# A change to a kernel

A Trainium2 kernel in raw Bass. Each change is traced through the code before it is run; then its result is given, and at the end why.

## The inputs

From the reference program:

~~~python
D_MODEL = 1024
BATCH = 1
SEQ = 256
DEPTH = 1
GRID_W = 64
CTX_LEN = 256
NH_M = 4
DQK_M = D_MODEL // 8
DV_M = D_MODEL // 4
MLSTM_CHUNK = 128
NH_D = 8
DH_D = D_MODEL // 16
Q_BLOCK = 128
ROPE_BASE = 10000.0
N_EXPERTS = 32
TOP_K = 4
D_FF = D_MODEL
SWIGLU_LIMIT = 7.0
SWIGLU_ALPHA = 1.702
EXPERT_BLOCK = 128
NORM_EPS = 1e-6
SPLIT_SIZES = (NH_M * DQK_M, NH_M * DQK_M, NH_M * DV_M, 4 * NH_M, NH_M * DV_M,
               NH_D * 2 * DH_D, NH_D * 2 * DH_D, NH_D * 2 * DH_D, D_MODEL, D_MODEL)
IN_COLS = sum(SPLIT_SIZES)
DEPTH_2 = 2
N_META = 16
BLOCK = 128
PAD = BLOCK - N_META
D_RNN = D_MODEL
LRU_BLOCKS = 8
LRU_BS = D_RNN // LRU_BLOCKS
LRU_C = 8.0
CONV_A = 4
N_Q_HEADS = 16
N_KV_HEADS = 2
HEAD_DIM = 64
Q_PER_KV = N_Q_HEADS // N_KV_HEADS
WINDOW = 128
Q_DIM = N_Q_HEADS * HEAD_DIM
KV_DIM = N_KV_HEADS * HEAD_DIM
EVEN_IN = 2 * D_RNN + Q_DIM + 2 * KV_DIM
EVEN_MIX = D_RNN + Q_DIM
D_SSM = 2 * D_MODEL
SSD_HEADDIM = 64
SSD_HEADS = D_SSM // SSD_HEADDIM
def setup_inputs(seed=0):
    out = dict(first_inputs(seed))
    for name, value in second_inputs(seed + 1).items():
        if name != "x":
            out[name + "_2"] = value
    return out
def setup_inputs(seed=0):
    import zlib
    import numpy as np
    out = dict(_drawn_inputs(seed))
    spreads = {}
    factors = {'mlstm_norm_g': 15.088,
     'diff_norm_g': 9.536,
     'router_b': 3.156,
     'exp_b1': 8.0,
     'exp_b2': 37.553,
     'l0_lru_b_a_2': 40.372,
     'l0_lru_b_x_2': 8.0,
     'l0_ffn_conv_b_2': 5.439,
     'l1_ssm_conv_b_2': 7.747,
     'l1_ffn_conv_b_2': 8.0,
     'norm2_g': 2.673}
    for name, (base, spread) in spreads.items():
        noise = np.random.default_rng([zlib.crc32(name.encode()), seed]).standard_normal(out[name].shape)
        drawn = base * np.exp(spread * noise) if base else spread * noise
        out[name] = jnp.asarray(drawn.astype(out[name].dtype))
    for name, factor in factors.items():
        out[name] = (out[name] * factor).astype(out[name].dtype)
    return out
~~~

## The kernel

This version passes the check below. Parts that the changes do not touch are left out, as marked.

~~~python
import math
from contextlib import ExitStack
import concourse.bass as bass
from concourse import mybir
import numpy as np
F32 = mybir.dt.float32
I32 = mybir.dt.int32
U32 = mybir.dt.uint32
ALU = mybir.AluOpType
ACT = mybir.ActivationFunctionType
AX_X = mybir.AxisListType.X
P = 128
D = 1024
KT = D // P
# ... lines 15 to 26 left out
CHUNK, QUAD = 8, 4
CHUNKS, QUADS = GROUPS // CHUNK, GROUPS // QUAD
# ... lines 29 to 40 left out
ITEMS, STARTS = [], []
# ... lines 42 to 49 left out
ITEM_OF = {g: n for n, (_, gs, _, _) in enumerate(ITEMS) for g in gs}
# ... lines 51 to 59 left out
def quad_due(n):
    done = [q for q in range(QUADS) if ITEM_OF[q * QUAD + QUAD - 1] == n - 2]
# ... lines 62 to 78 left out
L = META + T
# ... lines 80 to 82 left out
FT = FF2 // P
DS = 2 * D
ST = DS // P
# ... lines 86 to 91 left out
R = 6
UW = 2048
NL = 2
def layout(items):
    at, out = 0, {}
# ... lines 97 to 116 left out
        at, n = CONST[name]
# ... lines 118 to 173 left out
def pack_params(i):
    out = np.zeros((P, NPARAM), np.float32)
    def put(name, value):
        at, n = PARAM[name]
        out[:, at:at + n] = np.asarray(value).reshape(-1, n)
    both = np.stack([i["c"][0], i["c_ctx"]])
# ... lines 180 to 201 left out
    for n in (0, 1):
        put(f"f{n}_pre", columns(i[f"l{n}_ffn_pre_norm_2"]))
        put(f"f{n}_post", columns(i[f"l{n}_ffn_post_norm_2"]))
        put(f"f{n}_cw", columns(i[f"l{n}_ffn_conv_w_2"]).reshape(P, 3, 2, FT).transpose(0, 1, 3, 2))
        put(f"f{n}_cb", columns(i[f"l{n}_ffn_conv_b_2"]).reshape(P, 2, FT).transpose(0, 2, 1))
# ... lines 207 to 215 left out
def units(w):
    k, n = w.shape
    return w.reshape(k // P, P, n // 256, 256).transpose(2, 1, 0, 3).reshape(n // 256, P, -1)
def deep_units(w, parts):
# ... lines 220 to 225 stand in the diff
def tokens(x):
    return x.reshape(-1, KT, P).transpose(2, 1, 0)
def lay_out(i):
# ... lines 229 to 232 left out
    swap = np.arange(D).reshape(2, 8, HD).transpose(1, 0, 2).reshape(-1)
    w0 = np.concatenate([w0[:, D:2 * D], w0[:, :D], w0[:, 3 * D:], w0[:, 2 * D:3 * D][:, swap]], axis=1)
    wo0 = np.concatenate([i["l0_w_out_2"][:D], i["l0_w_out_2"][D:][swap]], axis=0)
    w1 = i["l1_w_in_2"]
    merge = [units(i["w_branch_a"][0]), units(i["w_branch_b"][0])]
    out = {
        "xT": tokens(i["x"][0]), "ctxT": tokens(i["ctx"][0]), "metaT": tokens(i["meta_tokens_2"]),
        "params": pack_params(i), "consts": constants(),
        "w_ada": i["ada_w"][0].reshape(KT, P, 3, UW).transpose(2, 0, 1, 3).reshape(24, P, UW),
        "w_proj": np.concatenate([units(a) for a in (q, k, v, o, dq, dk, dv)]),
        "w_gates": gates.reshape(KT, P, 16).transpose(1, 0, 2),
        "w_merge": np.concatenate([units(ga), units(gb), np.stack(merge, axis=1).reshape(8, P, -1)]),
        "w_out": units(i["w_out"][0]),
        "w_router": i["router_w"][0].reshape(KT, P, NE).transpose(1, 0, 2),
        "w_e1": i["exp_w1"][0].reshape(NE, KT, P, 2, 4, 2 * P).transpose(0, 1, 2, 4, 3, 5).reshape(NE, KT, P, -1),
        "w_e2": i["exp_w2"][0].reshape(NE, 4, 2, P, D).transpose(0, 1, 3, 2, 4).reshape(NE, 4, P, -1),
        "b1rows": i["exp_b1"][0], "b2rows": i["exp_b2"][0],
        "w_l0": units(w0),
        "w_lru": np.stack([i["l0_lru_w_a_2"], i["l0_lru_w_x_2"]]).transpose(2, 0, 1, 3),
        "w_l0o": deep_units(wo0, 1),
        "w_l1": units(w1[:, :3 * DS]),
        "w_dt": w1[:, 3 * DS:].reshape(KT, P, SH).transpose(1, 0, 2),
        "w_l1o": deep_units(i["l1_w_out_2"], 1),
# ... lines 256 to 268 stand in the diff
    def __call__(self, ins):
        ins.then_inc(self.sem, 1)
        self.n += 1
        self.eng.wait_ge(self.sem, self.n)
class LoopChain:
    def __init__(self, eng, sem, i, per):
        self.eng, self.sem, self.i, self.per, self.n = eng, sem, i, per, 0
# ... lines 276 to 279 left out
    def end(self):
        assert self.n == self.per, self.n
class Count:
    def __init__(self):
        self.unit = self.tile = self.out = self.norm = 0
def program(nc, dram, out):
    with ExitStack() as ctx:
        def sb(name, shape, dt=F32):
            return ctx.enter_context(nc.sbuf_tensor(name, shape, dt))
        sems = {}
        def sem(name):
            if name not in sems:
                sems[name] = ctx.enter_context(nc.semaphore(name))
            return sems[name]
        ring = sb("ring", [P, R, UW])
# ... lines 295 to 298 left out
        arena = sb("arena", [P, ARENA])
        small = sb("small", [P, 512])
        bank = ctx.enter_context(nc.psum_tensor("bank", [P, 8, 512], F32))
# ... lines 302 to 304 left out
        def take(*shape, at=None):
            n = int(np.prod(shape))
            a = Place.at if at is None else at
            if at is None:
                Place.at += n
            Place.top = max(Place.top, a + n)
            assert a + n <= ARENA, (a + n, ARENA)
            v = arena[:, a:a + n]
            if len(shape) == 2:
                v = v.rearrange("p (a b) -> p a b", a=shape[0])
            if len(shape) == 3:
                v = v.rearrange("p (a b c) -> p a b c", a=shape[0], b=shape[1])
            return v
        def prm(name, a=0, n=1):
            at = PARAM[name][0] + a
            return par[:, at:at + n]
        def cst(name, a=0, n=None):
            at, size = CONST[name]
            return con[:, at + a:at + a + (size if n is None else n)]
        ident, ones = cst("ident"), cst("ones")
        def units_of(name, first, last):
            return [(dram[name][n], UW) for n in range(first, last)]
# ... lines 327 to 329 left out
            if i % 2 == 0:
                stream += units_of("w_merge", i // 2, i // 2 + 1)
# ... lines 332 to 339 stand in the diff
        late = 11264
        ES = len(spare) + R + 1
        order, released, used = [], [], 0
        for n in range(NI + 1):
            if n < NI:
                e, groups, first, last = ITEMS[n]
                if first:
# ... lines 347 to 351 left out
            if n > 0:
                e, groups, first, last = ITEMS[n - 1]
                if first:
# ... lines 355 to 362 left out
        for n, unit in enumerate(order):
# ... lines 364 to 372 left out
        def slot_filled(pe, at):
            u = at.unit
            pe.wait_ge(sem(f"filled{u % R}"), 16 * (u // R + 1))
# ... lines 376 to 382 left out
        def tile_out(eng, at, last_in_unit):
            if last_in_unit:
                at.unit += 1
                eng.wait_ge(sem("unit_used"), at.unit)
# ... lines 387 to 402 left out
        def project(pe, at, n_units, rhs, n, first=None, behind=None, a=0):
            for unit in range(n_units):
                s = slot_filled(pe, at)
                for c in range(2):
                    o = out_bank(pe, at)
                    for k in range(KT):
                        if unit == 0 and c == 0 and first is not None:
                            first(k)
                        mm = pe.matmul(o[:, a:n], ring[:, s, k * 256 + c * P:k * 256 + (c + 1) * P], rhs(k),
                                       start=(k == 0), stop=(k == KT - 1))
                    mm.then_inc(sem("tile_done") if c == 0 else sem("unit_used"), 1)
# ... lines 414 to 419 stand in the diff
                for t in range(tiles):
                    o = out_bank(pe, at)
                    for k in range(KT):
                        mm = pe.matmul(o[:, 0:256], lhs(k, t), ring[:, s, k * 256:(k + 1) * 256],
                                       start=(k == 0), stop=(k == KT - 1))
                    mm.then_inc(sem("tile_done") if t < tiles - 1 else sem("unit_used"), 1)
                    if behind is not None:
                        behind(unit * tiles + t)
                at.unit += 1
        def project_deep(pe, at, parts, kt, rhs, n, outs=KT, first=None, done=None, a=0):
            for out in range(outs):
                o = out_bank(pe, at)
                for part in range(parts):
                    s = slot_filled(pe, at)
                    for k in range(kt):
                        if out == 0 and first is not None:
                            first(part * kt + k)
                        mm = pe.matmul(o[:, a:n], ring[:, s, k * P:(k + 1) * P], rhs(part * kt + k),
                                       start=(part == 0 and k == 0), stop=(part == parts - 1 and k == kt - 1))
                    mm.then_inc(sem("unit_used"), 1)
                    at.unit += 1
                if done is not None:
                    done(out)
        def x_turns(u):
            return (2 * u - 2, 2 * u - 1) if 1 <= u <= 6 else ()
        NB_NORM = 5
        def norm_squares(act, src, dst, tiles=KT):
            for k in range(tiles):
                act.activation(dst(k), src(k), ACT.Square).then_inc(sem("squares"), 1)
        def norm_sums(pe, at, sq, n, tiles=KT):
            for k in range(tiles):
                pe.wait_ge(sem("squares"), at.norm + k + 1)
                mm = pe.matmul(bank[:, NB_NORM, 0:n], ones, sq(k), start=(k == 0), stop=(k == tiles - 1))
            at.norm += tiles
            mm.then_inc(sem("norm_sum"), 1)
        def norm_root(act, at, dst, n, width, a=0):
            at.norm += 1
            act.wait_ge(sem("norm_sum"), at.norm)
            act.activation(dst, bank[:, NB_NORM, a:n], ACT.Sqrt, bias=cst("eps"), scale=1.0 / width)\
               .then_inc(sem("norm_root"), 1)
        def norm_inverse(dve, at, chain, rs):
            at.norm += 1
            dve.wait_ge(sem("norm_root"), at.norm)
# ... lines 463 to 551 left out
        Place.at = 30720
# ... lines 553 to 570 left out
        assert Place.at <= ARENA
        rs2 = small[:, 0:T]
        pgT = small[:, T:2 * T]
        order_i = sb("order_i", [P, NE], I32)
        topi = sb("topi", [P, TT, 8], U32)
        most_i = sb("most_i", [P, 1], I32)
# ... lines 577 to 582 stand in the diff
        ga = take(KT, L)
        xr = take(KT, L + 3)
        xc = take(KT, L)
# ... lines 586 to 588 left out
        q0 = take(KT, T)
# ... lines 590 to 595 left out
        th = sqb
        Place.at = second
        up = take(2, 2, L + 2)
# ... lines 599 to 604 stand in the diff
        xt = take(3, DS)
        dtr = take(L)
        csr = take(L)
# ... lines 608 to 610 left out
        strips = Place.at
# ... lines 612 to 617 left out
        assert strips + 4 * (2 * L + 3) <= strips + (2 + DECAYS) * SEG[2]
# ... lines 619 to 640 left out
        def _(sp):
            def fill(n, src, width):
                if n >= R:
                    sp.wait_ge(sem("unit_used"), n - R + 1)
                sp.dma_start(ring[:, n % R, 0:width], src).then_inc(sem(f"filled{n % R}"), 16)
# ... lines 646 to 652 left out
            for n, (at, j) in enumerate(order):
# ... lines 654 to 664 left out
                else:
                    sp.wait_ge(sem("unit_used"), MOE0 - (MOE0 - 1 - (s - len(spare))) % R)
# ... lines 667 to 671 left out
            with sp.If(most > 0):
                sp.wait_ge(sem("w2_item"), NI)
                sp.nop().then_inc(sem("more_used"), R)
                with sp.Fori(0, MORE) as b:
                    with sp.Fori(0, NE) as r:
                        e = sp.value_load(order_i[0:1, bass.ds(r, 1)], min_val=0, max_val=NE - 1)
                        for j in range(EU):
                            sp.wait_ge(sem("more_used"), (b * NE + r) * EU + (j + 1))
                            name, c = ("w_e1", j) if j < KT else ("w_e2", j - KT)
                            sp.dma_start(ring[:, j % R, :], dram[name][bass.ds(e, 1), c, :, :].rearrange("a p n -> (a p) n"))\
                              .then_inc(sem(f"expert_filled{j % R}"), 16)
                sp.wait_ge(sem("more_used"), R + MORE * NE * EU)
# ... lines 684 to 697 left out
        def _(act):
# ... lines 699 to 701 left out
            act.activation(cact[:, :, :], prm("c", 0, 16).unsqueeze(2).to_broadcast([P, 16, 16]), ACT.Silu).then_inc(sem("c_ready"), 1)
            act.wait_ge(sem("x_loaded"), 32)
            for k in range(KT):
                act.activation(sq.rearrange("p a (b c) -> p (a b) c", c=512)[:, k, 0:T], xT[:, k, :], ACT.Square)
                act.activation(sq.rearrange("p a (b c) -> p (a b) c", c=512)[:, k, T:2 * T], ctxT[:, k, :],
                               ACT.Square).then_inc(sem("squares"), 1)
            act.wait_ge(sem("ones_loaded"), 16)
            norm_root(act, at, rs, 512, D)
            act.wait_ge(sem("unit_used"), KT)
# ... lines 711 to 754 left out
            for i in range(8):
# ... lines 756 to 762 left out
                if i == 3:
                    act.wait_ge(sem("unit_used"), at.unit)
# ... lines 765 to 817 left out
            def sqrt_table():
                act.activation(lamc[:, 6:7], cst("eps"), ACT.Sqrt)
            act.activation(fin_w[:, :], fin_w2[:, :], ACT.Sqrt)
            act.wait_ge(sem("merged"), 1)
            for k in range(KT):
                tile_taken(act, at, k % 2 == 1)
                act.activation(sq2[:, k, :], xT[:, k, :], ACT.Square)
                act.activation(u2T[:, k, :], xT[:, k, :], ACT.Copy, scale=A2[:, k:k + 1]).then_inc(sem("squares"), 1)
            at.norm += 1
            act.wait_ge(sem("norm_sum"), at.norm)
            act.activation(rsc[:, :], bank[:, NB_NORM, 0:TT], ACT.Sqrt, bias=cst("eps"), scale=1.0 / D)\
               .then_inc(sem("norm_root"), 1)
# ... lines 830 to 917 left out
            with act.If(most > 0):
                more_barrier(act, 1)
                with act.Fori(0, MORE) as b:
                    with act.Fori(0, NE) as r:
# ... lines 922 to 930 left out
                        act.wait_ge(sem("more_used"), i * EU + (R + KT))
# ... lines 932 to 936 left out
                        act.wait_ge(sem("more_used"), i * EU + (R + EU))
# ... lines 938 to 948 left out
            def first_tiles():
                for k in range(KT):
                    act.wait_ge(sem("x2_ready"), k + 1)
                    act.activation(ym[:, k, META:], xT[:, k, :], ACT.Copy, scale=fin_g[:, k:k + 1]).then_inc(sem("ug_ready"), 1)
                    act.activation(sqb[:, k, META:], xT[:, k, :], ACT.Square, scale=fin_w[:, k:k + 1]).then_inc(sem("squares"), 1)
                at.h += KT
                at.norm += 1
                act.wait_ge(sem("norm_sum"), at.norm)
                act.activation(rsb[:, 0:META], bank[:, NB_NORM, 0:META], ACT.Sqrt, bias=cst("eps"), scale=1.0 / D)
                act.activation(rsb[:, META:], bank[:, NB_NORM, META:L], ACT.Sqrt, bias=cst("eps2"), scale=1.0 / D)\
                   .then_inc(sem("norm_root"), 1)
                at.norm += 1
                act.wait_ge(sem("norm_sum"), at.norm)
                act.activation(rs2, bank[:, 4, 0:T], ACT.Sqrt, bias=cst("eps"), scale=1.0 / D).then_inc(sem("norm_root"), 1)
            def pre_tiles(g, a=0):
                for k in range(KT):
                    act.wait_ge(sem("h_ready"), at.h + k + 1)
                    act.activation(ym[:, k, a:], hT[:, k, a:], ACT.Copy, scale=prm(g, k)).then_inc(sem("ug_ready"), 1)
                    act.activation(sqb[:, k, a:], hT[:, k, a:], ACT.Square).then_inc(sem("squares"), 1)
                at.h += KT
                norm_root(act, at, rsb[:, a:], L, D, a)
            def result_tiles(parts, g, a=0):
                sqrt_table()
                for k in range(KT):
                    for _ in range(parts - 1):
                        at.unit += 1
                    o, free = tile_out(act, at, True)
# ... lines 976 to 981 stand in the diff
                    if j >= 2:
                        act.wait_ge(sem("ffn_conv"), at.ffn + j - 1)
# ... lines 984 to 989 left out
                    if j >= 1:
                        ffn_gelu(j - 1, a2)
                ffn_gelu(FT - 1, a2)
                at.ffn += FT
            def ffn_gelu(j, a):
                act.wait_ge(sem("ffn_conv"), at.ffn + j + 1)
# ... lines 996 to 1042 left out
            def swa_exp(i):
# ... lines 1044 to 1049 left out
                act.activation(ssk[:, b, 0:n], snm[:, b, 0:n], ACT.Exp, bias=prm("sinks", i)).then_inc(sem("swa_exp"), 1)
# ... lines 1051 to 1067 left out
            for j in range(10):
# ... lines 1069 to 1071 left out
                if j < 8:
                    o, free = tile_out(act, at, j % 2 == 1)
                    act.activation(q0[:, j, 0:T], o[:, 0:T], ACT.Copy)
# ... lines 1075 to 1078 left out
                    swa_result(j - 2)
                if j >= 1:
                    swa_copy(2 * j - 1)
# ... lines 1082 to 1088 stand in the diff
                act.activation(zs[:, n, LATE:], zs[:, n, LATE:], ACT.Silu)
            act.wait_ge(sem("dt_step"), 2)
            act.activation(acl[0:SH, 0:1], prm("a_log")[0:SH, :], ACT.Exp)
            chain(act.activation(dt1[0:SH, :], dtr[0:SH, :], ACT.Abs))
            act.activation(dt1[0:SH, :], dt1[0:SH, :], ACT.Exp, scale=-1.0).then_inc(sem("dt_step"), 1)
            for n in range(2, ST):
                o, free = tile_out(act, at, n % 2 == 1)
                act.activation(zs[:, n, LATE:], o[:, LATE:L], ACT.Silu).then_inc(free, 1)
# ... lines 1097 to 1119 left out
            def ssm_square(n):
                act.wait_ge(sem("ssm_gated"), n + 1)
                act.activation(xb[:, n, LATE:], zs[:, n, LATE:], ACT.Square).then_inc(sem("squares"), 1)
# ... lines 1123 to 1133 left out
            sqrt_table()
            for n in range(ST - 3, ST):
                ssm_square(n)
            act.wait_ge(sem("group_step"), 1)
            act.activation(rs8g[:, LATE:], bank[:, 1, LATE:L], ACT.Sqrt, bias=cst("eps"), scale=1.0 / (DS // SG))\
# ... lines 1139 to 1145 stand in the diff
            chain = Chain(dve, sem("dve_chain"))
            dve.wait_ge(sem("par_loaded"), 16)
            norm_inverse(dve, at, chain, rs)
            def modulation(g, b):
# ... lines 1150 to 1152 left out
                bias = prm("ada_b", 16 * g, 16).rearrange("p (q c) -> p q c", q=4)
# ... lines 1154 to 1157 left out
            for j in range(2):
                chain(dve.scalar_tensor_tensor(out=A1[:, j, :], in0=mod[:, 8:16, j], scalar=1.0,
                                               in1=prm("norm1_g", 0, 8), op0=ALU.add, op1=ALU.mult))
# ... lines 1161 to 1251 left out
            dve.wait_ge(sem("squares"), 2 * KT)
# ... lines 1253 to 1394 left out
            step = Steps()
# ... lines 1396 to 1481 left out
            chain(dve.tensor_tensor(ym[:, :, 0:META], meta, prm("l0_pre", 0, 8).unsqueeze(2).to_broadcast([P, KT, META]), ALU.mult))
            chain(dve.tensor_tensor(sqb[:, :, 0:META], meta, meta, ALU.mult))
# ... lines 1484 to 1488 left out
            def scaled_tile(dst, last_in_unit, a):
                o, free = tile_out(dve, at, last_in_unit)
                dve.tensor_tensor(dst, o[:, a:L], rsb[:, a:], ALU.mult).then_inc(free, 1)
            def pre_norm(dst, a=0, a0=0):
                norm_inverse(dve, at, chain, rsb[:, a:])
                scaled_tile(dst(0), False, max(a, a0))
                for k in range(KT):
# ... lines 1496 to 1505 stand in the diff
                        dve.tensor_tensor(hT[:, k - 1, a:], hT[:, k - 1, a:], ym[:, k - 1, a:], ALU.add)\
                           .then_inc(sem("h_ready"), 1)
                at.post += KT
            def conv(dst, src, w, b, taps, last, a=0):
                chain(dve.tensor_scalar(dst, src[:, a:L], w(0), b, ALU.mult, ALU.add))
                for k in range(1, taps):
                    ins = dve.scalar_tensor_tensor(out=dst, in0=src[:, a + k:k + L], scalar=w(k), in1=dst,
                                                   op0=ALU.mult, op1=ALU.add)
                    if k < taps - 1 or last is None:
# ... lines 1515 to 1520 stand in the diff
                pre_norm(lambda c: up[:, 0, c, 2 + a:], a)
                def gated(j):
                    dve.wait_ge(sem("ffn_gelu"), at.ffn + j + 1)
                    dve.tensor_tensor(actF[:, j, a2:], gl[:, j % 2, a2:], cv[:, j % 2, 1, a2:], ALU.mult)\
                       .then_inc(sem("ffn_act"), 1)
                for j in range(FT):
                    for c in range(2):
# ... lines 1528 to 1532 left out
                        i = 2 * j + c
                        conv(cv[:, j % 2, c, a2:], up[:, j % 2, c, :], lambda k: prm(f"f{n}_cw", k * 44 + i),
# ... lines 1535 to 1542 stand in the diff
            chain(dve.memset(xr[:, :, 0:3], 0.0))
            pre_norm(lambda c: xr[:, c, 3:])
            for n in range(8):
# ... lines 1546 to 1550 left out
                conv(xc[:, n, :], xr[:, n, :], lambda k: prm("lru_cw", k * 8 + n), prm("lru_cb", n), 4, sem("xc_ready"))
# ... lines 1552 to 1555 left out
            chain(dve.tensor_scalar(lru2[:, :], prm("lru_lam", 0, 8), -1.0, 0.0, ALU.mult, ALU.max))
# ... lines 1557 to 1610 left out
            for k in range(KT):
                dve.scalar_tensor_tensor(out=xT[:, k, :], in0=xT[:, k, :], scalar=prm("final_g", k),
                                         in1=rs2, op0=ALU.mult, op1=ALU.mult).then_inc(sem("h_ready"), 1)
# ... lines 1614 to 1622 stand in the diff
            dve.wait_ge(sem("dt_step"), 1)
            dve.tensor_scalar(dtr[0:SH, :], bank[0:SH, 4, 0:L], prm("dt_bias")[0:SH, :], None, ALU.add)\
               .then_inc(sem("dt_step"), 1)
# ... lines 1626 to 1633 left out
            dve.tensor_tensor(diag[0:SH, :, :], csr[0:SH, T:L].unsqueeze(1).to_broadcast([SH, SH, META]),
                              ident[0:SH, 0:SH].unsqueeze(2).to_broadcast([SH, SH, META]), ALU.mult)\
# ... lines 1636 to 1669 left out
            def ssm_clamp(h):
# ... lines 1671 to 1673 left out
                dve.tensor_tensor(dec[:, h % DECAYS, 0:288].rearrange("p (a b) -> p a b", a=2),
                                  bank[:, ROW_BANKS[h % 4], 0:288].rearrange("p (a b) -> p a b", a=2),
                                  csp[:, :, h:h + 1].to_broadcast([P, 2, 144]), ALU.min).then_inc(sem("ssm_clamped"), 1)
# ... lines 1677 to 1699 left out
            ssm_result(ST - 1)
            dve.wait_ge(sem("group_step"), 2)
            dve.reciprocal(rs8g[:, LATE:], rs8g[:, LATE:]).then_inc(sem("group_step"), 1)
            for n in range(ST):
                g = n // 2
                dve.wait_ge(sem("group_spread"), g + 1)
                dve.scalar_tensor_tensor(out=zs[:, n, LATE:], in0=zs[:, n, LATE:], scalar=prm("gnorm", n),
                                         in1=bank[:, g % 6, LATE:L], op0=ALU.mult, op1=ALU.mult).then_inc(sem("zs_ready"), 1)
            for k in range(KT):
# ... lines 1709 to 1717 stand in the diff
            pool.dma_start(wg[:, :, :], dram["w_gates"]).then_inc(sem("con_loaded"), 16)
            pool.dma_start(con[:, FIRST:], dram["consts"][:, FIRST:]).then_inc(sem("con_loaded"), 16)
            pool.dma_start(wr[:, :, :], dram["w_router"]).then_inc(sem("con_loaded"), 16)
# ... lines 1721 to 1728 left out
            pool.wait_ge(sem("norm_root"), 2)
# ... lines 1730 to 1736 left out
                pool.tensor_tensor(xc[:, n, :], xc[:, n, :], ig[:, n, :], ALU.mult).then_inc(sem("lru_gated"), 1)
            for n in range(8):
# ... lines 1739 to 1758 stand in the diff
            def ada_unit(k, b):
                s = slot_filled(pe, at)
                for q in range(4):
                    mm = pe.matmul(bank[q * 32:(q + 1) * 32, b, :],
                                   cact[:, 2 * k:2 * k + 2, :],
                                   ring[:, s, q * 512:(q + 1) * 512], start=(k == 0), stop=(k == KT - 1))
                mm.then_inc(sem("unit_used"), 1)
                at.unit += 1
# ... lines 1767 to 1771 left out
            squares = sq.rearrange("p a (b c) -> p (a b) c", c=512)
            for n in range(KT):
# ... lines 1774 to 1776 left out
                for k in (2 * n - 4, 2 * n - 3) if 2 <= n <= 5 else ():
                    pe.wait_ge(sem("squares"), k + 1)
                    mm = pe.matmul(bank[:, NB_NORM, :], ones, squares[:, k, :], start=(k == 0), stop=(k == KT - 1))
                if n == 5:
                    mm.then_inc(sem("norm_sum"), 1)
# ... lines 1782 to 1790 left out
            project(pe, at, 2, u_lat, T, first=lambda k: pe.wait_ge(sem("u_ready"), k + 1))
# ... lines 1792 to 1835 left out
            def gate_tile(n):
# ... lines 1837 to 1844 left out
                mm.then_inc(sem("tile_done") if n % 2 == 0 else sem("unit_used"), 1)
# ... lines 1846 to 1875 left out
            for k in range(KT):
                pe.wait_ge(sem("squares"), at.norm + k + 1)
# ... lines 1878 to 1886 left out
            pe.matmul(bank[:, 4, 0:2], ones, lamc[:, 0:2], start=True, stop=True).then_inc(sem("lambda_step"), 1)
# ... lines 1888 to 1920 left out
            for k in range(KT):
                pe.wait_ge(sem("squares"), at.norm + k + 1)
# ... lines 1923 to 1932 left out
            for p in range(4):
                project(pe, at, 1, lambda k: aout[:, k, :], T)
                project(pe, at, 1, lambda k: bout[:, k, :], T, first=lambda k: pe.wait_ge(sem("bout_normed"), k + 1))
            pe.wait_ge(sem("merged"), 1)
            def x_routed(k):
                pe.wait_ge(sem("squares"), at.norm + k + 1)
# ... lines 1939 to 1941 left out
                if k == KT - 1:
                    mm.then_inc(sem("norm_sum"), 1)
# ... lines 1944 to 1956 left out
            pe.wait_ge(sem("norm_root"), 2)
# ... lines 1958 to 2033 left out
            def unit(e, j, first):
# ... lines 2035 to 2038 left out
            def w1_step(n, k):
                e, groups, first, last = ITEMS[n]
# ... lines 2041 to 2056 left out
            def w2(n):
                e, groups, first, last = ITEMS[n]
# ... lines 2059 to 2135 left out
            with pe.If(most > 0):
                more_barrier(pe, 1)
                with pe.Fori(0, MORE) as b:
                    with pe.Fori(0, NE) as r:
                        i = b * NE + r
                        def more_unit(j):
                            pe.wait_ge(sem(f"expert_filled{j % R}"), i * (16 * (EU // R)) + 16 * (fills[j % R] + j // R + 1))
# ... lines 2143 to 2187 left out
            at.unit = TAIL0
            def ub_k(k):
                return ub[:, k, :]
            def ub_first(k):
                pe.wait_ge(sem("ub_ready"), at.ub + k + 1)
            def row_sum(k):
                pe.wait_ge(sem("squares"), at.norm + k + 1)
                a = at.a
                mm = pe.matmul(bank[:, NB_NORM, a:L], ones, sqb[:, k, a:], start=(k == 0), stop=(k == KT - 1))
# ... lines 2197 to 2211 stand in the diff
                    pe.wait_ge(sem("ug_ready"), at.ub + k + 1)
                    if k >= 2:
                        row_sum(k - 2)
                s = slot_filled(pe, at)
                for c in range(2):
                    o = out_bank(pe, at)
                    for k in range(KT):
                        if c == 0:
                            unscaled(k)
                        mm = pe.matmul(o[:, a:L], ring[:, s, k * 256 + c * P:k * 256 + (c + 1) * P], ym[:, k, a:],
                                       start=(k == 0), stop=(k == KT - 1))
                    mm.then_inc(sem("tile_done") if c == 0 else sem("unit_used"), 1)
# ... lines 2224 to 2226 left out
                at.unit += 1
            def ffn(a=0, a2=0):
                pre_unit(a)
                project(pe, at, FT - 1, lambda k: ub[:, k, a:], L, first=ub_first, a=a)
# ... lines 2231 to 2239 stand in the diff
                    pe.wait_ge(sem("lru_gate_read"), n - 1)
                b = 2 * (n % 2)
# ... lines 2242 to 2246 left out
            for k in range(KT):
                mm = pe.matmul(bank[:, 4, 0:T], fin_inv[:, k:k + 1].to_broadcast([P, P]), sqb[:, k, META:],
                               start=(k == 0), stop=(k == KT - 1))
            mm.then_inc(sem("norm_sum"), 1)
            pe.wait_ge(sem("lru_loaded"), 16)
            project(pe, at, 3, ub_k, L, first=ub_first, behind=lambda c: lru_gates(c - 1) if c >= 1 else None)
            at.ub += KT
# ... lines 2254 to 2264 left out
            mm.then_inc(sem("unit_used"), 1)
            at.unit += 1
            def q_tile(j):
# ... lines 2268 to 2272 left out
                mm.then_inc(sem("tile_done") if j % 2 == 0 else sem("unit_used"), 1)
# ... lines 2274 to 2342 left out
            pe.matmul(bank[0:META, 3, :], ones[0:SH, 0:META], diag[0:SH, :, :], start=True, stop=True).then_inc(sem("dt_step"), 1)
# ... lines 2344 to 2390 left out
            def group_sum(n):
                pe.wait_ge(sem("squares"), at.norm + n + 1)
# ... lines 2393 to 2439 left out
        chain(dve.scalar_tensor_tensor(out=q, in0=q, scalar=1.0 / n, in1=e, op0=ALU.add, op1=ALU.mult))
    chain(dve.scalar_tensor_tensor(out=q, in0=q, scalar=1.0, in1=s, op0=ALU.add, op1=ALU.mult))
# ... lines 2442 to 2454 left out
~~~

## The check

Each version is built for the chip and then run in the instruction-level simulator with its race detector on. The run must end, and the outputs must be finite and agree with the reference within bounds. A version can fail by a data race, a semaphore race, a deadlock, NaN or inf, wrong values, a read of memory that it has not written, or a refusal by the build. The simulator fills memory that was never written with NaN and refuses most reads of bytes that still belong to an earlier tile.

## Change 1, to the kernel above

~~~diff
--- before.py
+++ after.py
@@ -220,6 +220,10 @@
     k, n = w.shape
     kt = k // P // parts
     return w.reshape(parts, kt, P, n // P, P).transpose(3, 0, 2, 1, 4).reshape(n // P * parts, P, kt * P)
+def pair_units(w):
+    k, n = w.shape
+    blocks = w.reshape(k // (2 * P), 2, P, n // (2 * P), 2, P).transpose(3, 4, 1, 2, 0, 5).reshape(n // (2 * P), 2, 2, P, -1)
+    return np.stack([blocks[:, 1, 0], blocks[:, 0, 0], blocks[:, 0, 1], blocks[:, 1, 1]], axis=1).reshape(n // (2 * P) * 4, P, -1)
 def interleave(w):
     k, n = w.shape
     return w.reshape(k, 2, n // 256, P).transpose(0, 2, 1, 3).reshape(k, n)
@@ -256,13 +260,15 @@
     }
     for n in (0, 1):
         out[f"w_up{n}"] = units(interleave(i[f"l{n}_ffn_w_up_2"]))
-        out[f"w_down{n}"] = deep_units(i[f"l{n}_ffn_w_down_2"], 2)
+        out[f"w_down{n}"] = pair_units(i[f"l{n}_ffn_w_down_2"])
     return {name: np.ascontiguousarray(a) for name, a in out.items()}
 ARENA = 31744
 LATE, LAST = META - 2, META
 LAST_PHASE = 5
 DECAYS = 6
 MERGE0 = (56, 48, 80)
+PAIRS = FT // 2
+SEVEN_BANKS = ((0, 1, 2), (3, 4, 5))
 class Chain:
     def __init__(self, eng, sem):
         self.eng, self.sem, self.n = eng, sem, 0
@@ -332,8 +338,9 @@
         stream += units_of("w_merge", 4, 16) + units_of("w_out", 0, 4)
         MOE0 = len(stream)
         EU = 12
-        tail = []
+        tail, first_unit = [], {}
         for name in ("w_l0", "w_l0o", "w_up0", "w_down0", "w_l1", "w_l1o", "w_up1", "w_down1"):
+            first_unit[name] = MOE0 + len(tail)
             tail += [(dram[name][n], dram[name].shape[2]) for n in range(dram[name].shape[0])]
         TAIL0 = MOE0
         spare = [9216, 15360, 17408, 19456, 21504, 26624, 28672]
@@ -414,6 +421,58 @@
                     if behind is not None:
                         behind(2 * unit + c)
                 at.unit += 1
+        def weight_sum(n, i):
+            w = even[:, i, :] if n % 2 == 0 else odd1 if i == 0 else odd[:, i - 1, :]
+            return w.rearrange("p (q m) -> p q m", m=P)
+        def ring_block(s):
+            return ring[:, s, 0:PAIRS * P].rearrange("p (q m) -> p q m", m=P)
+        def halves(x, j, l, a):
+            h = (L - a) // 2
+            return x.rearrange("p (q j) t -> p q j t", j=2)[:, :, j, a + l * h:a + (l + 1) * h]
+        def project_pairs(pe, at, a, act0, sum0):
+            h = (L - a) // 2
+            b11, b21, b22 = halves(actF, 0, 0, a), halves(actF, 1, 0, a), halves(actF, 1, 1, a)
+            for o in range(KT // 2):
+                n = at.pair
+                low, mid, high = SEVEN_BANKS[n % 2]
+                a11, a12, a22 = [ring_block((at.unit + i) % R) for i in (1, 2, 3)]
+                def filled(i):
+                    pe.wait_ge(sem(f"filled{(at.unit + i) % R}"), 16 * ((at.unit + i) // R + 1))
+                def product(b, part, w, x, qs, act=None):
+                    for q in qs:
+                        if act is not None:
+                            pe.wait_ge(sem("ffn_act"), act0 + 2 * q + act)
+                        mm = pe.matmul(bank[:, b, part * h:(part + 1) * h], w[:, q, :], x[:, q, 0:h],
+                                       start=(q == 0), stop=(q == PAIRS - 1))
+                    return mm
+                every, rest = range(PAIRS), range(PAIRS)
+                if n >= 2:
+                    pe.wait_ge(sem("pair_step"), 2 * n - 2)
+                filled(1)
+                if o == 0:
+                    rest = range(PAIRS - 1, PAIRS)
+                    product(low, 0, a11, b11, range(PAIRS - 1), 1)
+                    pe.wait_ge(sem("down_sums"), 4 * n + 2)
+                    pe.wait_ge(sem("act_sums"), sum0 + PAIRS // 2)
+                    product(mid, 1, weight_sum(n, 0), asum[:, 0], range(PAIRS - 1))
+                    filled(3)
+                    product(high, 1, a22, asum[:, 3], range(PAIRS - 1))
+                pe.wait_ge(sem("down_sums"), 4 * n + 3)
+                product(low, 0, a11, b11, rest, 1 if o == 0 else None).then_inc(sem("unit_used"), 1)
+                filled(2)
+                product(low, 1, a12, b21, every, 2 if o == 0 else None).then_inc(sem("unit_used"), 1)
+                pe.wait_ge(sem("down_sums"), 4 * n + 4)
+                if o == 0:
+                    pe.wait_ge(sem("act_sums"), sum0 + PAIRS // 2 + 1)
+                product(low, 2, weight_sum(n, 1), asum[:, 1], every[0:1]).then_inc(sem("unit_used"), 1)
+                product(low, 2, weight_sum(n, 1), asum[:, 1], every[1:]).then_inc(sem("pair_banks"), 1)
+                product(mid, 1, weight_sum(n, 0), asum[:, 0], rest)
+                product(mid, 0, weight_sum(n, 2), asum[:, 2], every).then_inc(sem("pair_banks"), 1)
+                filled(3)
+                product(high, 1, a22, asum[:, 3], rest)
+                product(high, 0, weight_sum(n, 3), b22, every).then_inc(sem("unit_used"), 1)
+                at.unit += 4
+                at.pair += 1
         def project_tokens(pe, at, n_units, lhs, tiles, behind=None):
             for unit in range(n_units):
                 s = slot_filled(pe, at)
@@ -577,6 +636,7 @@
         Place.at = 0
         ub = take(KT, L)
         sqb = take(KT, L)
+        ym_at = Place.at
         ym = take(KT, L)
         rsb = take(L)
         second = Place.at
@@ -599,6 +659,11 @@
         cv = take(2, 2, L)
         gl = take(2, L)
         actF = take(FT, L)
+        asum = take(4, PAIRS, L // 2)
+        even = take(4, PAIRS * P)
+        odd = take(3, PAIRS * P)
+        odd1 = take(PAIRS * P, at=second)
+        assert PAIRS * P <= 2 * 2 * (L + 2) + 2 * 2 * L
         Place.at = second
         zs = take(ST, L)
         xb = take(CT, L)
@@ -976,6 +1041,22 @@
                     act.activation(sqb[:, k, a:], o[:, a:L], ACT.Square).then_inc(sem("squares"), 1)
                     act.activation(ym[:, k, a:], o[:, a:L], ACT.Copy, scale=prm(g, k)).then_inc(free, 1)
                 norm_root(act, at, rsb[:, a:], L, D, a)
+            at.pair = 0
+            def pair_tiles(a):
+                h = (L - a) // 2
+                for o in range(KT // 2):
+                    low = SEVEN_BANKS[at.pair % 2][0]
+                    act.wait_ge(sem("pair_banks"), 2 * at.pair + 1)
+                    act.activation(ym[:, 2 * o, a:].rearrange("p (l t) -> p l t", l=2),
+                                   bank[:, low, 0:h].unsqueeze(1).to_broadcast([P, 2, h]), ACT.Copy).then_inc(sem("pair_step"), 1)
+                    if o == 0:
+                        sqrt_table()
+                    at.pair += 1
+                    act.wait_ge(sem("pair_step"), 2 * at.pair)
+                    for k in (2 * o, 2 * o + 1):
+                        act.activation(sqb[:, k, a:], ym[:, k, a:], ACT.Square).then_inc(sem("squares"), 1)
+                at.unit += 2 * KT
+                norm_root(act, at, rsb[:, a:], L, D, a)
             def ffn(n, a=0, a2=0):
                 pre_tiles(f"f{n}_pre", a)
                 for j in range(FT):
@@ -1082,7 +1163,7 @@
             swa_result(8)
             result_tiles(1, "l0_post")
             ffn(0)
-            result_tiles(2, "f0_post")
+            pair_tiles(0)
             pre_tiles("l1_pre")
             for n in range(2):
                 tile_taken(act, at, n == 1)
@@ -1139,7 +1220,7 @@
                .then_inc(sem("group_step"), 1)
             result_tiles(1, "l1_post", LATE)
             ffn(1, LATE, LAST)
-            result_tiles(2, "f1_post", LAST)
+            pair_tiles(LAST)
         @block.vector
         def _(dve):
             at = Count()
@@ -1496,10 +1577,13 @@
                     dve.tensor_tensor(ub[:, k, a:], ym[:, k, a:], rsb[:, a:], ALU.mult).then_inc(sem("ub_ready"), 1)
                 scaled_tile(dst(1), True, max(a, a0))
             at.post = 0
-            def post_norm(a=0):
+            def post_norm(a=0, g=None):
                 norm_inverse(dve, at, chain, rsb[:, a:])
                 for k in range(KT + 1):
-                    if k < KT:
+                    if k < KT and g is not None:
+                        dve.scalar_tensor_tensor(out=ym[:, k, a:], in0=ym[:, k, a:], scalar=prm(g, k), in1=rsb[:, a:],
+                                                 op0=ALU.mult, op1=ALU.mult).then_inc(sem("post_scaled"), 1)
+                    elif k < KT:
                         dve.tensor_tensor(ym[:, k, a:], ym[:, k, a:], rsb[:, a:], ALU.mult).then_inc(sem("post_scaled"), 1)
                     if k > 0:
                         dve.wait_ge(sem("post_scaled"), at.post + k)
@@ -1515,6 +1599,53 @@
                         chain(ins)
                     else:
                         ins.then_inc(last, 1)
+            at.pair = at.sums = 0
+            def act_sums(q0, q1, a):
+                h = (L - a) // 2
+                b11, b12, b21, b22 = [halves(actF, j, l, a)[:, q0:q1] for j in range(2) for l in range(2)]
+                t1, t2, t3, t4 = [asum[:, i, q0:q1, 0:h] for i in range(4)]
+                dve.wait_ge(sem("ffn_act"), at.ffn + 2 * q1)
+                chain(dve.tensor_tensor(t1, b12, b11, ALU.subtract))
+                dve.tensor_tensor(t3, b22, b12, ALU.subtract)
+                chain(dve.tensor_tensor(t2, b22, t1, ALU.subtract))
+                dve.tensor_tensor(t4, b21, t2, ALU.subtract).then_inc(sem("act_sums"), 1)
+            def down_sum(n, unit, i):
+                a21, a11, a12, a22 = [ring_block((unit + c) % R) for c in range(4)]
+                for c in ((0, 1), (3,), (), (2,))[i]:
+                    dve.wait_ge(sem(f"filled{(unit + c) % R}"), 16 * ((unit + c) // R + 1))
+                if i >= 2:
+                    dve.wait_ge(sem("down_sums"), 4 * n + i)
+                if i == 0:
+                    ins = dve.tensor_tensor(weight_sum(n, 2), a11, a21, ALU.subtract)
+                elif i == 1:
+                    ins = dve.tensor_tensor(weight_sum(n, 0), a21, a22, ALU.add)
+                elif i == 2:
+                    ins = dve.tensor_tensor(weight_sum(n, 1), weight_sum(n, 0), a11, ALU.subtract)
+                else:
+                    ins = dve.tensor_tensor(weight_sum(n, 3), a12, weight_sum(n, 1), ALU.subtract)
+                ins.then_inc(sem("down_sums"), 1)
+            def pair_tiles(a):
+                h = (L - a) // 2
+                for o in range(KT // 2):
+                    n, at.pair = at.pair, at.pair + 1
+                    low, mid, high = SEVEN_BANKS[n % 2]
+                    v = ym[:, 2 * o:2 * o + 2, a:].rearrange("p c (l t) -> p c l t", l=2)
+                    start = ym_at + 2 * o * L + a + h
+                    inner = arena[:, start:start + 2 * (L - h)].rearrange("p (x t) -> p x t", x=2)[:, :, 0:h]
+                    if o < KT // 2 - 1:
+                        down_sum(n + 1, at.unit + 4, 0)
+                    dve.wait_ge(sem("pair_step"), 2 * n + 1)
+                    chain(dve.tensor_tensor(v[:, 0], v[:, 0], bank[:, low, h:3 * h].rearrange("p (x t) -> p x t", x=2), ALU.add))
+                    if o < KT // 2 - 1:
+                        for i in (1, 2, 3):
+                            down_sum(n + 1, at.unit + 4, i)
+                    dve.wait_ge(sem("pair_banks"), 2 * n + 2)
+                    chain(dve.tensor_tensor(v[:, 1, 0], v[:, 0, 1], bank[:, mid, 0:h], ALU.add))
+                    chain(dve.tensor_tensor(v[:, :, 1], inner, bank[:, mid, h:2 * h].unsqueeze(1).to_broadcast([P, 2, h]), ALU.add))
+                    at.unit += 4
+                    dve.wait_ge(sem("unit_used"), at.unit)
+                    dve.tensor_tensor(inner, inner, bank[:, high, 0:2 * h].rearrange("p (x t) -> p x t", x=2), ALU.add)\
+                       .then_inc(sem("pair_step"), 1)
             def ffn(n, a=0, a2=0):
                 at0 = at.out
                 chain(dve.memset(up[:, :, :, 0:2], 0.0))
@@ -1535,8 +1666,20 @@
                              prm(f"f{n}_cb", i), 3, sem("ffn_conv") if c == 1 else None, a2)
                     if j >= 1:
                         gated(j - 1)
+                    if j >= 4 and j % 4 == 0:
+                        act_sums(j // 2 - 2, j // 2, a2)
+                    down = first_unit[f"w_down{n}"]
+                    if j == FT - 4:
+                        down_sum(at.pair, down, 0)
+                    if j == FT - 2:
+                        down_sum(at.pair, down, 1)
+                    if j == FT - 1:
+                        down_sum(at.pair, down, 2)
                 gated(FT - 1)
+                act_sums(PAIRS - 1, PAIRS, a2)
+                down_sum(at.pair, down, 3)
                 at.ffn += FT
+                pair_tiles(a2)
             at.ffn = 0
             at.unit = TAIL0
             at0 = at.out
@@ -1614,9 +1757,7 @@
             dve.wait_ge(sem("h_ready"), KT)
             post_norm()
             ffn(0)
-            at.unit += 2 * KT
-            at.out += KT
-            post_norm()
+            post_norm(0, "f0_post")
             chain(dve.memset(xp[:, :, 0:3], 0.0))
             chain(dve.memset(csr[:, :], 0.0))
             pre_norm(lambda c: zs[:, c, LATE:], 0, LATE)
@@ -1709,9 +1850,7 @@
                 tile_skip(at, True)
             post_norm(LATE)
             ffn(1, LATE, LAST)
-            at.unit += 2 * KT
-            at.out += KT
-            post_norm(LAST)
+            post_norm(LAST, "f1_post")
         @block.gpsimd
         def _(pool):
             pool.wait_ge(sem("unit_used"), 4)
@@ -1739,20 +1878,22 @@
                 pool.wait_ge(sem("lru_scanned"), n + 1)
                 pool.wait_ge(sem("lru_gelu"), n + 1)
                 pool.tensor_tensor(mix[:, n, :], ga[:, n, :], ig[:, n, :], ALU.mult).then_inc(sem("lru_mixed"), 1)
-            def add_squares(step, done, a=0):
-                for k in range(1, KT - 1):
+            def add_squares(added, done, a=0, direct=1):
+                for k in range(1, KT - direct):
                     pool.wait_ge(sem("squares"), done + k + 1)
                     pool.tensor_tensor(sqb[:, 0, a:], sqb[:, 0, a:], sqb[:, k, a:], ALU.add).then_inc(sem("square_part"), 1)
-                    pool.wait_ge(sem("square_part"), (KT - 2) * step + k)
+                    added += 1
+                    pool.wait_ge(sem("square_part"), added)
                 pool.nop().then_inc(sem("square_sum"), 1)
-            add_squares(0, 5 * KT)
-            add_squares(1, 7 * KT)
+                return added
+            added = add_squares(0, 5 * KT)
+            added = add_squares(added, 7 * KT, 0, 2)
             phase(pool, 5)
             for n in range(ST):
                 pool.wait_ge(sem("ssm_y_read"), n + 1)
                 pool.tensor_tensor(zs[:, n, LATE:], zs[:, n, LATE:], xb[:, n, LATE:], ALU.mult).then_inc(sem("ssm_gated"), 1)
-            add_squares(2, 9 * KT + ST, LATE)
-            add_squares(3, 11 * KT + ST, LAST)
+            added = add_squares(added, 9 * KT + ST, LATE)
+            add_squares(added, 11 * KT + ST, LAST, 2)
         @block.tensor
         def _(pe):
             at = Count()
@@ -2197,15 +2338,16 @@
                 if k == KT - 1:
                     mm.then_inc(sem("norm_sum"), 1)
                     at.norm += KT
-            def result_sum(out):
+            def result_sum(out, direct=1):
                 if out == KT - 1:
                     a = at.a
                     at.post += 1
                     pe.wait_ge(sem("square_sum"), at.post)
                     pe.matmul(bank[:, NB_NORM, a:L], ones, sqb[:, 0, a:], start=True, stop=False)
-                    pe.wait_ge(sem("squares"), at.norm + KT)
-                    pe.matmul(bank[:, NB_NORM, a:L], ones, sqb[:, KT - 1, a:], start=False, stop=True)\
-                      .then_inc(sem("norm_sum"), 1)
+                    for k in range(KT - direct, KT):
+                        pe.wait_ge(sem("squares"), at.norm + k + 1)
+                        mm = pe.matmul(bank[:, NB_NORM, a:L], ones, sqb[:, k, a:], start=False, stop=(k == KT - 1))
+                    mm.then_inc(sem("norm_sum"), 1)
                     at.norm += KT
             def pre_unit(a=0):
                 def unscaled(k):
@@ -2231,9 +2373,10 @@
                 at.ub += KT
                 at.ffn += FT
                 at.a = a2
-                project_deep(pe, at, 2, FT // 2, lambda k: actF[:, k, a2:], L, done=result_sum, a=a2,
-                             first=lambda k: pe.wait_ge(sem("ffn_act"), at.ffn - FT + k + 1))
-            at.ub = at.ffn = at.a = at.post = 0
+                project_pairs(pe, at, a2, at.ffn - FT, at.sums)
+                at.sums += PAIRS // 2 + 1
+                result_sum(KT - 1, 2)
+            at.ub = at.ffn = at.a = at.post = at.pair = at.sums = 0
             def lru_gates(n):
                 pe.wait_ge(sem("xc_ready"), n + 1)
                 if n >= 2:
~~~

### Trace

1. Hunks in order.
 - `pair_units`: new host layout for `w_down0/1`, four blocks per output pair. `PAIRS = FT // 2`, `SEVEN_BANKS = ((0,1,2),(3,4,5))`.
 - `first_unit`: start index of each tail weight.
 - `weight_sum`, `ring_block`, `halves`, `project_pairs`: PE products in banks 0 to 5; semaphores `pair_step`, `down_sums`, `act_sums`, `pair_banks`, `unit_used`, `ffn_act`.
 - Arena: `asum`, `even`, `odd`, and `odd1` at `second`.
 - ACT `pair_tiles`: low bank into `ym`, squares into `sqb`.
 - DVE: `post_norm` with a gain, `act_sums`, `down_sum`, `pair_tiles`; the unit and out skips are removed.
 - Pool `add_squares`: `direct`, running count.
 - PE `result_sum`: `direct`, called once with 2 after the pairs.

2. Layout. The stride 44 in `prm(f"f{n}_cw", k * 44 + i)` gives FT = 22, so PAIRS = 11. The reshape gives (11,2,128,4,2,128), and the transpose gives (pair, output half, input half, P, q, m). The stack is A21, A11, A12, A22: 16 units of 1408 columns. The old layout also gave 8*2 units of 11*128 columns. Counts and width agree.

3. Algebra. The weight sums are S1 = A21+A22 (slot 0), S2 = S1-A11 (1), S3 = A11-A21 (2), S4 = A12-S2 (3). The activation sums are t1 = B12-B11, t2 = B22-t1, t3 = B22-B12, t4 = B21-t2. Low holds A11B11, A12B21, S2t2; mid holds S3t3, S1t1; high holds S4B22, A22t4. ACT copies P1 to both halves of tile 0. DVE then forms C11 and U2, next U3 = U2+P7, next U2+P5 and C22 = U3+P5, and finally adds the two high parts. `inner` starts at a+h and steps L-h, so it names (tile 0, half 1) and (tile 1, half 0). Adding S4B22 and A22t4 there gives C12 and C21. The algebra is right, and t4 has the sign that addition needs.

4. Sizes. With a=0, h=136 and 3h=408; with a=16, h=128. Both stay below 512 fp32, so each output keeps to one bank. `asum` is 4*11*136 = 5984 columns. `odd1` takes 1408 columns of `up` (1096) and `cv` (1088). Does its first write, in DVE `pair_tiles` o=0, hit a live `cv`? `act_sums(PAIRS - 1, PAIRS, a2)` waits `ffn_act` to at.ffn+22, so all gates have read it, and those waited for all gelus. Closed. Lines 553 to 570 are left out, so what else lies above 30720 cannot be compared with the end of `odd`.

5. Ring slots. For a pair with base u, PE increments `unit_used` four times. The first follows `down_sums` 4n+3, so the DVE reads of A21 are over. The second follows A11's product and sums. The third comes after `down_sums` 4n+4, so A12 is free. The last is behind both high products, so A22 is free. Closed.

6. Could the early `down_sum` deadlock? At j=18 it needs units down and down+1; the latter's fill waits `unit_used` at down-4, or 18 of 22 up units. At j=20 down+3 needs down-2, or 20 up units. DVE has reached those tiles. In `pair_tiles`, sum 1 of the next pair needs u+7, thus `unit_used` u+2, which PE reaches without DVE's later steps. No cycle.

7. Counts. `act_sums` runs at j=4,8,12,16,20 and once at the end: 6, matching `PAIRS // 2 + 1`. The fifth covers q 8 and 9 and waits for 20 gates; `gated(19)` has been issued. `pair_step` alternates ACT 2n+1, DVE 2n+2. PE at n=2 waits for 2, so pair 0 is fully read. Pool's first call adds 6 and the second 5; the running `added` covers both.

8. Accumulation groups. In pair 0, low part 0, mid part 1 and high part 1 stay open in three different banks. Each gets its q=10 before the other part of its bank starts. The Trainium skill's PSUM page says a `first_mm` matmul clears the written-bits of the whole bank in the written quadrants; no open group is cut. Closed.

9. Banks against other users. `lru_gates` uses 0 to 3 beside an ordinary `project`, and the group spread uses 0 to 5. The exact output banks are in left-out lines 387 to 402, so overlap of banks 0 to 5 with the last up tiles is not decided here. Bank 5, however, is printed: `NB_NORM = 5`, and `SEVEN_BANKS[1][2]` is also 5.

10. Is bank 5 read before the norm sum takes it? The last pair of the first FFN is n=3, so high = 5. DVE's last step at o=3 is `dve.tensor_tensor(inner, inner, bank[:, high, 0:2 * h]...)`, after `unit_used`, and only its completion raises `pair_step` to 8.
 PE, having issued pair 3, enters `result_sum(KT - 1, 2)`: `pe.wait_ge(sem("square_sum"), at.post)`, then `pe.matmul(bank[:, NB_NORM, a:L], ones, sqb[:, 0, a:], start=True, stop=False)`. This writes columns 0:272 of bank 5, exactly 0:2h.

11. Does `square_sum` imply that the DVE read is over? Pool runs `range(1, KT - direct)` with direct=2, so k=1..5, with the last wait at done+6. Squares 0..5 come from ACT o=0,1,2; the last two need `pair_step` 6, meaning pair 2. Nothing in that chain reaches pair 3. The waits on squares k=6 and 7, which do require `pair_step` 8, stand after the start matmul. PE's other waits at pair 3 are `pair_step` 4, the fills and `down_sums` up to 16; all precede the bank-5 read in DVE's program. The read and the overwrite are therefore unordered.

12. Can timing hide it? After `pair_step` 6, Pool needs two squares and its last additions before `square_sum`. DVE must wait for both squares, ACT's next copy, then do three chained additions before reading high. Provided that PE has finished pair 3, the norm matmul can well come first, replacing S4B22 and A22t4. The same skill page says a TensorE write beside a VectorE read in one bank and quadrant is a collision. The second FFN repeats it with n=7, bank 5, columns 16:272 against 0:256.

13. Remaining places. DVE's `post_norm` scales `ym` after `norm_root`, which follows all squares, so it does not overtake ACT. All engines stop counting outputs for the down projection: ACT and DVE drop KT, and PE no longer calls `out_bank`. ACT and DVE add 16 units, PE 4*4. Closed.

14. Ranking. Arithmetic, ring and counts hold. The fault is the unordered write of bank 5 by the first norm matmul against DVE's read of the last pair's high bank, present in both FFNs. Wrong values would be its consequence, but with the race detector on, the data race is expected to be reported first.

Verdict before the run: it fails with a data race (chance of passing: 6 in 100).

### Result

The version failed with a data race.

~~~text
PsumBankConflict: PSUM bank conflict (core 0): DVE READ(bank) and the earlier PE WRITE(bank) both use PSUM bank 5, partitions 0-31, and nothing orders them: the earlier instruction is PE instruction #6635 and engine DVE is only synchronized with PE instructions through #6634.
Prior Instruction I-18621 :  PE Matmult wait:S[square_sum]>=2 out=[dt.float32@bank_set+2560:[[4096, 128], [1, 272]]] in=[dt.float32@arena_set+2176:[[31744, 128], [1, 272]], dt.float32@con_set+128:[[3670, 128], [1, 128]]] start_tensor_calc=True stop_tensor_calc=False tile_size=(128, 128) tile_position=(0, 0) 
Current Instruction I-8627 : DVE TensorTensor wait:S[unit_used]>=127 out=[dt.float32@arena_set+6120:[[31744, 128], [1, 272]]] in=[dt.float32@arena_set+6120:[[31744, 128], [1, 272]], dt.float32@bank_set+2560:[[4096, 128], [1, 272]]] op=AluOpType.add  update:S[pair_step]++1
~~~

## Trying a fix

Steps 10 and 11 found this fault: PE #6635, waiting only for `square_sum` 2, writes bank 5 columns 0:272 while DVE I-8627 reads them. A repair can order PE after `pair_step` 8; one wait before `result_sum(KT - 1, 2)` serves both FFNs and leaves the bank plan alone.

~~~diff
--- before.py
+++ after.py
@@ -2376,4 +2376,5 @@
                 project_pairs(pe, at, a2, at.ffn - FT, at.sums)
                 at.sums += PAIRS // 2 + 1
+                pe.wait_ge(sem("pair_step"), 2 * at.pair)
                 result_sum(KT - 1, 2)
             at.ub = at.ffn = at.a = at.post = at.pair = at.sums = 0
~~~

After the pairs `at.pair` is 4, then 8 in the second FFN, so the wait asks for 8 and 16, which only DVE's last high-bank addition raises. That addition needs nothing from the norm matmul, so no cycle arises. The main remaining risk is a fault hidden behind this one in the second FFN or later: output banks in left-out lines, arena overlap, or a value bound. Chance of passing: 85 in 100.

The patched version passed the check.

The pass confirms that the wait on `pair_step` removes the conflict and that no second fault lay behind it in the check; the patched version was not run on a chip. It cures the fault. It gives up the overlap of the start matmul with the last pair's final additions. Awaiting squares k = 7 before the start matmul in `result_sum` would give the same order.

## Why change 1 failed

The rule that decides the case is that a matmul into a PSUM bank must be ordered against every access that another engine makes to the same bank and partitions; here it must come after the last read of what the bank holds. A semaphore that stands for an earlier part of the work, here the additions up to square 5, does not give that order. The rule comes from the code's missing order and from the check's bank conflict.

In the kernel before the change the start matmul also wrote bank 5, but `project_deep` took its output from `out_bank`, whose lines are left out, so its banks likely kept clear of the norm bank.

On a chip (not run) the same bytes can be lost, and the Trainium skill's PSUM page says that a TensorE write beside a VectorE read in one bank and quadrant collides and returns wrong data.

The trace in hindsight. The forecast before the run was right, and steps 10 and 11 decided it. Step 9 left the ordinary output banks open because those lines are left out, and step 4 left the arena's upper end open; the patched version's pass settles both for the check only. The second-FFN instance named in step 12 (n = 7) was not shown by the message; the patched version orders it too, since `2 * at.pair` is then 16.

To carry over. When a change assigns fixed PSUM banks to new products, compare every bank with those other phases hard-code, and check that the first matmul into a shared bank waits for the last read, not merely for an earlier partial count such as squares 1 to 5.
